# A change to a kernel

A Trainium2 kernel in Tile. Each change is traced through the code before it is run; then its result is given, and at the end why.

## The inputs

From the reference program:

~~~python
D_MODEL = 1024
BATCH = 1
SEQ = 1024
DEPTH = 1
CHUNK = 64
Q_BLOCK = 128
D_MIX = D_MODEL
SB_HEADS = 8
SB_HEAD_DIM = 64
DSA_HEADS = 8
DSA_HEAD_DIM = 64
DSA_KV_RANK = 128
IDX_HEADS = 8
IDX_DIM = 64
DSA_MAX_TOPK = 256
D_FF = 4 * D_MODEL
N_BUCKETS = 32
MAX_DISTANCE = 128
EPS = 1e-6
SB_QKV = 3 * SB_HEADS * SB_HEAD_DIM
DSA_Q = DSA_HEADS * DSA_KV_RANK
DSA_KV = DSA_KV_RANK
IDX_Q = IDX_HEADS * IDX_DIM
IDX_K = IDX_DIM
IDX_W = IDX_HEADS
D_IN_PROJ = SB_QKV + DSA_Q + DSA_KV + IDX_Q + IDX_K + IDX_W
SPLITS = [SB_QKV, SB_QKV + DSA_Q, SB_QKV + DSA_Q + DSA_KV,
          SB_QKV + DSA_Q + DSA_KV + IDX_Q, SB_QKV + DSA_Q + DSA_KV + IDX_Q + IDX_K]
kernel_name = "hybrid_stickbreak_dsa_adaln_trunk"
_drawn_inputs = setup_inputs
def setup_inputs(seed: int = 0) -> dict:
    key = jax.random.key(seed)
    ks = jax.random.split(key, 20)
    f32 = jnp.float32
    def nrm(k, shape, scale):
        return jax.random.normal(k, shape, f32) * scale
    def gain(k, shape):
        return 1.0 + 0.02 * jax.random.normal(k, shape, f32)
    return {
        "x": nrm(ks[0], (BATCH, SEQ, D_MODEL), 1.0),
        "c": nrm(ks[1], (BATCH, D_MODEL), 1.0),
        "w_mod": nrm(ks[2], (DEPTH, D_MODEL, 6 * D_MODEL), 0.5 * D_MODEL ** -0.5),
        "b_mod": nrm(ks[3], (DEPTH, 6 * D_MODEL), 0.02),
        "g_attn": gain(ks[4], (DEPTH, D_MODEL)),
        "w_in": nrm(ks[5], (DEPTH, D_MODEL, D_IN_PROJ), D_MODEL ** -0.5),
        "kv_norm_g": gain(ks[6], (DEPTH, DSA_KV_RANK)),
        "w_uv": nrm(ks[7], (DEPTH, DSA_HEADS, DSA_KV_RANK, DSA_HEAD_DIM), DSA_KV_RANK ** -0.5),
        "g_out_a": gain(ks[8], (DEPTH, SB_HEADS * SB_HEAD_DIM)),
        "g_out_b": gain(ks[9], (DEPTH, DSA_HEADS * DSA_HEAD_DIM)),
        "w_out": nrm(ks[10], (DEPTH, D_MIX, D_MODEL), D_MIX ** -0.5),
        "g_mlp": gain(ks[11], (DEPTH, D_MODEL)),
        "w_up": nrm(ks[12], (DEPTH, D_MODEL, D_FF), D_MODEL ** -0.5),
        "w_down": nrm(ks[13], (DEPTH, D_FF, D_MODEL), D_FF ** -0.5),
        "rel_bias": nrm(ks[14], (N_BUCKETS, DSA_HEADS), 0.2),
        "g_final": gain(ks[15], (D_MODEL,)),
    }
def setup_inputs(seed=0):
    import zlib
    import numpy as np
    out = dict(_drawn_inputs(seed))
    spreads = {}
    factors = {'g_attn': 5.461,
     'kv_norm_g': 8.0,
     'g_out_a': 8.0,
     'g_out_b': 8.0,
     'g_mlp': 6.756,
     'rel_bias': 5.292,
     'g_final': 2.839}
    for name, (base, spread) in spreads.items():
        noise = np.random.default_rng([zlib.crc32(name.encode()), seed]).standard_normal(out[name].shape)
        drawn = base * np.exp(spread * noise) if base else spread * noise
        out[name] = __import__('jax').numpy.asarray(drawn.astype(out[name].dtype))
    for name, factor in factors.items():
        out[name] = (out[name] * factor).astype(out[name].dtype)
    return out
~~~

## The kernel

This version passes the check below.

~~~python
from contextlib import ExitStack
import concourse.bass as bass
import concourse.tile as tile
from concourse import mybir
from concourse.masks import make_identity
from concourse._compat import with_exitstack
F32 = mybir.dt.float32
F32R = mybir.dt.float32r
BF16 = mybir.dt.bfloat16
I32 = mybir.dt.int32
AF = mybir.ActivationFunctionType
OP = mybir.AluOpType
PSUM = bass.MemoryType.PSUM
DRAM = bass.MemoryType.DRAM
P = 128
S = 1024
D = 1024
KT = 8
HD = 64
NB = 8
DFF = 4096
TOPK = 256
EPS = 1e-6
NEG = -1e30
LOW = -3e38
C_Q, C_K, C_V, C_DQ, C_KV, C_IQ, C_IK = 0, 512, 1024, 1536, 2560, 2688, 3200
FFG = 4
DBG = {}
@with_exitstack
def tile_trunk(ctx: ExitStack, tc: tile.TileContext, x, w_mod, w_in, w_uv, w_out, w_up, w_down,
               rel_bias, onehot, cT, b_modT, b_mod, g_attnT, g_mlpT, g_oT, kv_gT, g_final, out):
    nc = tc.nc
    V, A, G, T, SY = nc.vector, nc.scalar, nc.gpsimd, nc.tensor, nc.sync
    def dbg(name, ap):
        if name in DBG:
            SY.dma_start(DBG[name], ap)
    cp = ctx.enter_context(tc.tile_pool(name="const", bufs=1))
    hp = ctx.enter_context(tc.tile_pool(name="hpool", bufs=32))
    wp = ctx.enter_context(tc.tile_pool(name="wpool", bufs=2))
    dp = ctx.enter_context(tc.tile_pool(name="dram", bufs=1, space=DRAM))
    ident = cp.tile([P, P], F32, name="ident")
    make_identity(nc, ident)
    identb = cp.tile([P, P], BF16, name="identb")
    V.tensor_copy(identb, ident)
    ones = cp.tile([P, P], F32, name="ones")
    V.memset(ones, 1.0)
    mhalf = cp.tile([P, 1], F32, name="mhalf")
    V.memset(mhalf, -0.5)
    causal = cp.tile([P, P], BF16, name="causal")
    G.memset(causal, 0.0)
    G.affine_select(out=causal, in_=causal, compare_op=OP.is_gt, fill=NEG, base=0,
                    pattern=[[-1, P]], channel_multiplier=1)
    chunkm = cp.tile([P, P], BF16, name="chunkm")
    V.memset(chunkm, 0.0)
    V.memset(chunkm[0:64, 64:128], NEG)
    modT = cp.tile([P, 48], F32, name="modT")
    bmT = cp.tile([P, 48], F32, name="bmT")
    SY.dma_start(bmT, b_modT)
    gaT = cp.tile([P, 8], F32, name="gaT")
    SY.dma_start(gaT, g_attnT)
    gmT = cp.tile([P, 8], F32, name="gmT")
    SY.dma_start(gmT, g_mlpT)
    goT = cp.tile([P, 8], F32, name="goT")
    SY.dma_start(goT, g_oT)
    kvg = cp.tile([P, 1], F32, name="kvg")
    SY.dma_start(kvg, kv_gT)
    c_sb = cp.tile([P, 8], F32, name="c_sb")
    SY.dma_start(c_sb, cT)
    c_act = cp.tile([P, 8], F32, name="c_act")
    A.activation(c_act, c_sb, AF.Sigmoid)
    V.tensor_tensor(c_act, c_act, c_sb, op=OP.mult)
    def rstd(dst, ss, n):
        G.tensor_scalar(dst, ss, 1.0 / n, EPS, op0=OP.mult, op1=OP.add)
        G.tensor_tensor(dst, dst, mhalf[:, 0:1], op=OP.pow)
    def split(hi, lo, src, hi_eng=None, lo_eng=None):
        if hi_eng is V:
            V.tensor_copy(hi, src)
        else:
            A.activation(hi, src, AF.Copy)
        (lo_eng or V).tensor_tensor(lo, src, hi.bitcast(F32), op=OP.subtract)
    def mm3(ps, ah, al, bh, bl, start, stop):
        T.matmul(ps, ah, bh, start=start, stop=False)
        T.matmul(ps, ah, bl, start=False, stop=False)
        T.matmul(ps, al, bh, start=False, stop=stop)
    scr = {n: dp.tile([P, S], F32, name=f"o_{n}") for n in range(8)}
    biasd = dp.tile([8, 384], F32, name="biasd")
    hTh, hTl = {}, {}
    with ExitStack() as pctx:
        bp = pctx.enter_context(tc.tile_pool(name="bpool", bufs=1))
        pp = pctx.enter_context(tc.tile_pool(name="psb", bufs=1, space=PSUM))
        def ztile(name):
            return pp.tile([P, S], F32, tag="z", bufs=2, name=name)
        def pjtile(name):
            return pp.tile([P, 512], F32, tag="pj", bufs=1, name=name)
        def trtile(name):
            return pp.tile([P, 512], F32, tag="tr", bufs=2, name=name)
        def avtile(name):
            return pp.tile([P, 512], F32, tag="av", bufs=1, name=name)
        xnT = {}
        for hf in range(2):
            xs = []
            for t4 in range(4):
                tt = hf * 4 + t4
                xt = bp.tile([P, D], F32, tag="wk", bufs=4, name=f"x{tt}")
                SY.dma_start(xt, x[tt * P:(tt + 1) * P, :])
                st = bp.tile([P, 2], F32, tag="st", bufs=4, name=f"xst{tt}")
                jk = bp.tile([P, D], BF16, tag="jk", bufs=1, name=f"xjk{tt}")
                A.activation(jk, xt, AF.Square, accum_out=st[:, 0:1])
                rstd(st[:, 1:2], st[:, 0:1], D)
                V.tensor_scalar(xt, xt, st[:, 1:2], None, op0=OP.mult)
                xs.append(xt)
            for kt in range(KT):
                ps = trtile(f"xT{hf}_{kt}")
                for t4 in range(4):
                    T.transpose(ps[:, t4 * P:(t4 + 1) * P], xs[t4][:, kt * P:(kt + 1) * P], ident)
                if hf == 0:
                    xnT[kt] = bp.tile([P, S], F32, tag="qk" if kt < 6 else "kl", bufs=6 if kt < 6 else 2,
                                      name=f"xnT{kt}")
                A.activation(xnT[kt][:, hf * 512:(hf + 1) * 512], ps, AF.Copy)
        wm = w_mod.rearrange("(kt p) n -> p kt n", p=P)
        def mod_cols(ct, eng):
            raw = wp.tile([P, KT, P], F32, tag="wr", bufs=2, name=f"wm{ct}")
            eng.dma_start(raw, wm[:, :, ct * P:(ct + 1) * P])
            return raw
        A1 = cp.tile([P, 8], F32, name="A1")
        for kt in range(KT):
            for ct in (kt, 8 + kt):
                raw = mod_cols(ct, SY)
                ps = avtile(f"pm{ct}")
                for k in range(KT):
                    T.matmul(ps[:, 0:1], raw[:, k, :], c_act[:, k:k + 1], start=k == 0, stop=k == KT - 1)
                V.tensor_tensor(modT[:, ct:ct + 1], ps[:, 0:1], bmT[:, ct:ct + 1], op=OP.add)
            V.scalar_tensor_tensor(A1[:, kt:kt + 1], modT[:, 8 + kt:9 + kt], 1.0, gaT[:, kt:kt + 1],
                                   op0=OP.add, op1=OP.mult)
            for hf in range(2):
                hTh[kt, hf] = hp.tile([P, 512], F32R, tag="h", name=f"hh{kt}_{hf}")
                hTl[kt, hf] = hp.tile([P, 512], F32R, tag="h", name=f"hl{kt}_{hf}")
                src = xnT[kt][:, hf * 512:(hf + 1) * 512]
                A.activation(hTh[kt, hf], src, AF.Identity, bias=modT[:, kt:kt + 1], scale=A1[:, kt:kt + 1])
                V.tensor_scalar(src, src, A1[:, kt:kt + 1], modT[:, kt:kt + 1], op0=OP.mult, op1=OP.add)
                V.tensor_tensor(hTl[kt, hf], src, hTh[kt, hf].bitcast(F32), op=OP.subtract)
        dbg("hTh0", hTh[0, 0].bitcast(F32))
        wi = w_in.rearrange("(kt p) n -> p kt n", p=P)
        def wsplit(src, name, m=P):
            raw = wp.tile([P, KT, P], F32, tag="wr", bufs=2, name=f"wr{name}")
            SY.dma_start(raw[:, :, :m], src)
            hi = wp.tile([P, KT, P], F32R, tag="ws", bufs=4, name=f"wh{name}")
            lo = wp.tile([P, KT, P], F32R, tag="ws", bufs=4, name=f"wl{name}")
            split(hi[:, :, :m], lo[:, :, :m], raw[:, :, :m], A, G)
            return hi, lo
        def proj(ps, w, hf, m=P, c0=0, c1=512):
            hi, lo = w
            for kt in range(KT):
                mm3(ps, hi[:, kt, :m], lo[:, kt, :m], hTh[kt, hf][:, c0:c1], hTl[kt, hf][:, c0:c1],
                    kt == 0, kt == KT - 1)
        w = wsplit(wi[:, :, C_IK:C_IK + 72], "ik", 72)
        ikd = bp.tile([P, S], F32R, tag="qk", bufs=6, name="ikd")
        ikl = bp.tile([P, S], F32R, tag="kl", bufs=2, name="ikl")
        iwT = bp.tile([72, S], F32, tag="qk", bufs=6, name="iwT")
        for hf in range(2):
            cs = slice(hf * 512, hf * 512 + 512)
            ps = pjtile(f"ik{hf}")
            proj(ps[:72], w, hf, 72)
            A.activation(ikd[0:64, cs], ps[0:64], AF.Copy)
            A.activation(ikd[64:128, cs], ps[0:64], AF.Copy)
            A.activation(iwT[64:72, cs], ps[64:72], AF.Copy)
            V.tensor_tensor(ikl[0:64, cs], ps[0:64], ikd[0:64, cs].bitcast(F32), op=OP.subtract)
            V.tensor_tensor(ikl[64:128, cs], ps[0:64], ikd[0:64, cs].bitcast(F32), op=OP.subtract)
        iw = cp.tile([P, NB, 8], F32, name="iw")
        ps = avtile("iwps")
        for b in range(2, NB):
            T.transpose(ps[:, b * 8:b * 8 + 8], iwT[64:72, b * P:(b + 1) * P], ident[64:72, 64:72])
        V.tensor_scalar(iw[:, 2:, :], ps[:, 16:64].rearrange("p (b j) -> p b j", j=8), 8.0 ** -0.5, None, op0=OP.mult)
        widths = {b: P * (b + 1) for b in range(NB)}
        sc = {b: bp.tile([P, widths[b]], F32, name=f"sc{b}") for b in range(2, NB)}
        def stack_q(ps, cs, te, to):
            A.activation(te[0:64, cs], ps[0:64], AF.Copy)
            A.activation(to[64:128, cs], ps[64:128], AF.Copy)
            V.tensor_tensor(te[64:128, cs], ps[0:64], te[0:64, cs].bitcast(F32), op=OP.subtract)
            V.tensor_tensor(to[0:64, cs], ps[64:128], to[64:128, cs].bitcast(F32), op=OP.subtract)
        def qk2(ps, qs, kd, kl, par, qc, n, last):
            r = slice(64 * par, 64 * par + 64)
            for c0 in range(0, n, 512):
                c1 = min(n, c0 + 512)
                T.matmul(ps[:, c0:c1], qs[:, qc], kd[:, c0:c1], start=True, stop=False)
                T.matmul(ps[:, c0:c1], qs[r, qc], kl[r, c0:c1], start=False, stop=last and True)
        for t in range(4):
            w = wsplit(wi[:, :, C_IQ + t * P:C_IQ + (t + 1) * P], f"iq{t}")
            te = bp.tile([P, S], F32R, tag="qk", bufs=6, name=f"iqe{t}")
            to = bp.tile([P, S], F32R, tag="qk", bufs=6, name=f"iqo{t}")
            for hf, c0 in ((0, 256), (1, 0)):
                ps = pjtile(f"iq{t}_{hf}")
                proj(ps[:, c0:512], w, hf, P, c0, 512)
                stack_q(ps[:, c0:512], slice(hf * 512 + c0, hf * 512 + 512), te, to)
            for par, qs in ((0, te), (1, to)):
                j = 2 * t + par
                for b in range(2, NB):
                    n = widths[b]
                    z = ztile(f"iz{j}_{b}")
                    qk2(z, qs, ikd, ikl, par, slice(b * P, (b + 1) * P), n, True)
                    r = bp.tile([P, S], F32, tag="wk", bufs=4, name=f"ir{j}_{b}")
                    A.activation(r[:, :n], z[:, :n], AF.Relu, scale=0.125)
                    if j == 0:
                        V.tensor_scalar(sc[b], r[:, :n], iw[:, b, 0:1], None, op0=OP.mult)
                    else:
                        V.scalar_tensor_tensor(sc[b], r[:, :n], iw[:, b, j:j + 1], sc[b], op0=OP.mult, op1=OP.add)
        for b in range(2, NB):
            V.memset(sc[b][0:64, widths[b] - 64:], LOW)
            dbg(f"sc{b}", sc[b])
        mk = {b: bp.tile([P, widths[b]], BF16, name=f"mk{b}") for b in range(2, NB)}
        groups = [(2, 4, 6), (3, 5, 7)]
        thr, cnt, fb = {}, {}, {}
        for g in range(2):
            thr[g] = cp.tile([P, 3], I32, name=f"thr{g}")
            cnt[g] = cp.tile([P, 3], F32, name=f"cnt{g}")
            fb[g] = cp.tile([P, 3], I32, name=f"fb{g}")
            V.memset(thr[g], 0)
        def count(g, op):
            for j, b in enumerate(groups[g]):
                jk = bp.tile([P, S], BF16, tag="jk", bufs=1, name=f"tk_jk{b}")
                V.tensor_scalar(jk[:, :widths[b]], sc[b], thr[g].bitcast(F32)[:, j:j + 1], 0.5 - TOPK,
                                op0=op, op1=OP.add, accum_out=cnt[g][:, j:j + 1])
        def topk_step(i):
            for g in range(2):
                count(g, OP.is_ge)
                c = cnt[g].bitcast(I32)
                if i == 31:
                    V.tensor_scalar(thr[g], c, 31, 1 << 30, op0=OP.arith_shift_right, op1=OP.bitwise_xor)
                    continue
                V.tensor_scalar(fb[g], c, 31, i, op0=OP.logical_shift_right, op1=OP.logical_shift_left)
                V.scalar_tensor_tensor(thr[g], fb[g], (1 << i) >> 1, thr[g], op0=OP.bitwise_or, op1=OP.bitwise_xor)
        def topk_mask(b):
            g = b % 2
            j = groups[g].index(b)
            n = widths[b]
            t = thr[g].bitcast(F32)[:, j:j + 1]
            eq = bp.tile([P, S], F32, tag="wk", bufs=4, name=f"eq{b}")
            cs = bp.tile([P, S], F32, tag="wk", bufs=4, name=f"cs{b}")
            V.tensor_scalar(eq[:, :n], sc[b], t, None, op0=OP.is_equal)
            V.tensor_tensor_scan(cs[:, :n], eq[:, :n], eq[:, :n], 0.0, op0=OP.add, op1=OP.bypass)
            V.scalar_tensor_tensor(cs[:, :n], cs[:, :n], cnt[g][:, j:j + 1], eq[:, :n], op0=OP.is_le, op1=OP.mult)
            V.scalar_tensor_tensor(cs[:, :n], sc[b], t, cs[:, :n], op0=OP.is_gt, op1=OP.add)
            V.tensor_scalar(mk[b], cs[:, :n], -1.0, -NEG, op0=OP.add, op1=OP.mult)
            dbg(f"mk{b}", mk[b])
        va = {}
        def v_group(g):
            ws = []
            for k2 in range(2):
                raw = wp.tile([P, 4, 256], F32, tag="wr", bufs=2, name=f"wrv{g}_{k2}")
                SY.dma_start(raw, wi[:, 4 * k2:4 * k2 + 4, C_V + g * 256:C_V + (g + 1) * 256])
                hi = wp.tile([P, 4, 256], F32R, tag="ws", bufs=4, name=f"whv{g}_{k2}")
                lo = wp.tile([P, 4, 256], F32R, tag="ws", bufs=4, name=f"wlv{g}_{k2}")
                split(hi, lo, raw, A, G)
                ws.append((hi, lo))
            for t2 in range(4):
                vt = bp.tile([P, 2, 4, P], F32R, tag="va", bufs=5, name=f"va{g}_{t2}")
                ps = pjtile(f"v{g}_{t2}")
                for u in range(2):
                    tt = 2 * t2 + u
                    hf, c0 = tt // 4, (tt % 4) * P
                    for kt in range(KT):
                        hi, lo = ws[kt // 4]
                        mm3(ps[:, u * 256:(u + 1) * 256], hTh[kt, hf][:, c0:c0 + P], hTl[kt, hf][:, c0:c0 + P],
                            hi[:, kt % 4, :], lo[:, kt % 4, :], kt == 0, kt == KT - 1)
                v_split(vt, ps)
                va[g, t2] = vt
        def v_split(vt, ps):
            pv = ps.rearrange("p (u h d) -> p u h d", u=2, h=4)
            A.activation(vt[:, :, :, 0:64], pv, AF.Copy)
            V.tensor_tensor(vt[:, :, :, 64:128], pv, vt[:, :, :, 0:64].bitcast(F32), op=OP.subtract)
        def av_pair(i, w0, w1, vs, hh, ot, par, nm):
            ps = avtile(f"av{nm}_{i}")
            nk = 2 * i + 2
            for k0 in range(0, nk, 2):
                tr = trtile(f"tr{nm}_{i}_{k0}")
                last = k0 + 1 == nk - 1
                for u in range(2):
                    kt = k0 + u
                    if not (last and u == 1):
                        T.transpose(tr[:, u * 256:u * 256 + P], w0[:, kt * P:(kt + 1) * P], ident)
                    T.transpose(tr[:, u * 256 + (0 if last and u else P):][:, :P], w1[:, kt * P:(kt + 1) * P], ident)
                n = 384 if last else 512
                wt = bp.tile([P, 2, 512], F32R, tag="wt", bufs=2, name=f"wt{nm}_{i}_{k0}")
                A.activation(wt[:, 0, :n], tr[:, :n], AF.Copy)
                V.tensor_tensor(wt[:, 1, :n], tr[:, :n], wt[:, 0, :n].bitcast(F32), op=OP.subtract)
                for u in range(2):
                    kt = k0 + u
                    half = last and u == 1
                    dst = ps[:, P:256] if half else ps[:, 0:256]
                    vv = vs[kt // 2][:, kt % 2, hh, :]
                    for l in range(2):
                        rhs = wt[:, l, 256:384] if half else wt[:, l, u * 256:(u + 1) * 256]
                        T.matmul(dst, vv, rhs, start=kt == 0 and l == 0, stop=half and l == 1)
            tmp = bp.tile([64, 256], F32, tag="ot2", bufs=2, name=f"tm{nm}_{i}")
            A.activation(tmp, ps[64:128, 0:256], AF.Copy)
            V.tensor_tensor(ot[64 * par:64 * par + 64, i * 256:(i + 1) * 256], ps[0:64, 0:256], tmp, op=OP.add)
        def sb_project(pr):
            w = wsplit(wi[:, :, C_Q + pr * P:C_Q + (pr + 1) * P], f"q{pr}")
            qe = bp.tile([P, S], F32R, tag="qk", bufs=6, name=f"qe{pr}")
            qo = bp.tile([P, S], F32R, tag="qk", bufs=6, name=f"qo{pr}")
            for hf in range(2):
                ps = pjtile(f"q{pr}_{hf}")
                proj(ps, w, hf)
                stack_q(ps, slice(hf * 512, hf * 512 + 512), qe, qo)
            w = wsplit(wi[:, :, C_K + pr * P:C_K + (pr + 1) * P], f"k{pr}")
            ke = bp.tile([P, S], F32R, tag="qk", bufs=6, name=f"ke{pr}")
            ko = bp.tile([P, S], F32R, tag="qk", bufs=6, name=f"ko{pr}")
            kl = bp.tile([P, S], F32R, tag="kl", bufs=2, name=f"kl{pr}")
            for hf in range(2):
                cs = slice(hf * 512, hf * 512 + 512)
                ps = pjtile(f"k{pr}_{hf}")
                proj(ps, w, hf)
                for r in (0, 64):
                    A.activation(ke[r:r + 64, cs], ps[0:64], AF.Copy)
                    A.activation(ko[r:r + 64, cs], ps[64:128], AF.Copy)
                V.tensor_tensor(kl[0:64, cs], ps[0:64], ke[0:64, cs].bitcast(F32), op=OP.subtract)
                V.tensor_tensor(kl[64:128, cs], ps[64:128], ko[64:128, cs].bitcast(F32), op=OP.subtract)
            return (qe, ke), (qo, ko), kl
        def sb_head(pr, par, qkv, ot):
            q, k = qkv[par]
            kl = qkv[2]
            h = 2 * pr + par
            for i in range(4):
                ws = []
                for b in (2 * i, 2 * i + 1):
                    n = widths[b]
                    z = ztile(f"sz{h}_{b}")
                    qc = slice(b * P, (b + 1) * P)
                    r = slice(64 * par, 64 * par + 64)
                    for c0 in range(0, n, 512):
                        c1 = min(n, c0 + 512)
                        dg = c1 == n
                        T.matmul(z[:, c0:c1], q[:, qc], k[:, c0:c1], start=True, stop=False)
                        T.matmul(z[:, c0:c1], q[r, qc], kl[r, c0:c1], start=False, stop=not dg)
                        if dg:
                            T.matmul(z[:, n - P:n], identb, causal, start=False, stop=True)
                    be = bp.tile([P, S], F32, tag="wk", bufs=4, name=f"be{h}_{b}")
                    m = bp.tile([P, S], F32, tag="wk", bufs=4, name=f"m{h}_{b}")
                    A.activation(m[:, :n], z[:, :n], AF.Sigmoid, scale=-0.125)
                    A.activation(be[:, :n], z[:, :n], AF.Sigmoid, scale=0.125)
                    V.tensor_tensor_scan(m[:, :n][:, ::-1], m[:, :n][:, ::-1], m[:, :n][:, ::-1], 1.0,
                                         op0=OP.mult, op1=OP.bypass)
                    V.tensor_tensor(be[:, :n - 1], be[:, :n - 1], m[:, 1:n], op=OP.mult)
                    ws.append(be)
                g = h // 4
                av_pair(i, ws[0], ws[1], [va[g, t] for t in range(4)], h % 4, ot, par, f"s{h}")
        v_group(0)
        qkv = sb_project(0)
        it = 31
        for pr in range(4):
            nxt = sb_project(pr + 1) if pr < 3 else None
            if pr == 1:
                v_group(1)
            ot = bp.tile([P, S], F32, tag="ot", bufs=1, name=f"ota{pr}")
            for par in range(2):
                for _ in range(4 if pr or par else 8):
                    if it >= 0:
                        topk_step(it)
                        it -= 1
                sb_head(pr, par, qkv, ot)
            SY.dma_start(scr[pr], ot)
            dbg(f"oa{pr}", ot)
            qkv = nxt
        while it >= 0:
            topk_step(it)
            it -= 1
        for g in range(2):
            count(g, OP.is_gt)
            V.tensor_scalar(cnt[g], cnt[g], -1.0, 0.5, op0=OP.mult, op1=OP.add)
        for b in range(2, NB):
            topk_mask(b)
        w = wsplit(wi[:, :, C_KV:C_KV + P], "kv")
        kvh = bp.tile([P, S], F32R, tag="kl", bufs=2, name="kvh")
        kvl = bp.tile([P, S], F32R, tag="kl", bufs=2, name="kvl")
        for hf in range(2):
            cs = slice(hf * 512, hf * 512 + 512)
            ps = pjtile(f"kv{hf}")
            proj(ps, w, hf)
            sq = bp.tile([P, S], F32, tag="wk", bufs=4, name=f"kvsq{hf}")
            A.activation(sq[:, 0:512], ps, AF.Square)
            A.activation(sq[:, 512:], ps, AF.Copy)
            p2 = avtile(f"kvss{hf}")
            T.matmul(p2, ones, sq[:, 0:512], start=True, stop=True)
            rs = bp.tile([P, S], F32, tag="wk", bufs=4, name=f"kvrs{hf}")
            V.tensor_scalar(rs[:, :512], p2, 1.0 / P, EPS, op0=OP.mult, op1=OP.add)
            G.tensor_tensor(rs[:, :512], rs[:, :512], mhalf[:, 0:1].to_broadcast([P, 512]), op=OP.pow)
            V.scalar_tensor_tensor(sq[:, 512:], sq[:, 512:], kvg[:, 0:1], rs[:, :512], op0=OP.mult, op1=OP.mult)
            split(kvh[:, cs], kvl[:, cs], sq[:, 512:])
        dbg("kvh", kvh.bitcast(F32))
        rb = cp.tile([32, 8], F32, name="rb")
        SY.dma_start(rb, rel_bias)
        oh = bp.tile([32, 384], F32, tag="wk", bufs=4, name="oh")
        SY.dma_start(oh, onehot)
        ps = avtile("bias")
        T.matmul(ps[0:8, 0:384], rb, oh, start=True, stop=True)
        fb8 = bp.tile([8, 384], F32, tag="ot2", bufs=2, name="fb8")
        V.tensor_copy(fb8, ps[0:8, 0:384])
        SY.dma_start(biasd, fb8)
        vb = {}
        def vb_group(g):
            raw = wp.tile([P, 4, 64], F32, tag="wr", bufs=2, name=f"wru{g}")
            SY.dma_start(raw, w_uv[4 * g:4 * g + 4].rearrange("h r d -> r h d"))
            hi = wp.tile([P, 4, 64], F32R, tag="ws", bufs=4, name=f"whu{g}")
            lo = wp.tile([P, 4, 64], F32R, tag="ws", bufs=4, name=f"wlu{g}")
            split(hi, lo, raw, A, G)
            hi2, lo2 = hi.rearrange("p h d -> p (h d)"), lo.rearrange("p h d -> p (h d)")
            for t2 in range(4):
                vt = bp.tile([P, 2, 4, P], F32R, tag="va", bufs=5, name=f"vb{g}_{t2}")
                ps = pjtile(f"vb{g}_{t2}")
                for u in range(2):
                    cs = slice((2 * t2 + u) * P, (2 * t2 + u + 1) * P)
                    mm3(ps[:, u * 256:(u + 1) * 256], kvh[:, cs], kvl[:, cs], hi2, lo2, True, True)
                v_split(vt, ps)
                vb[g, t2] = vt
        def ds_project(h):
            w = wsplit(wi[:, :, C_DQ + h * P:C_DQ + (h + 1) * P], f"dq{h}")
            qh = bp.tile([P, S], F32R, tag="qk", bufs=6, name=f"dqh{h}")
            ql = bp.tile([P, S], F32R, tag="qk", bufs=6, name=f"dql{h}")
            for hf in range(2):
                cs = slice(hf * 512, hf * 512 + 512)
                ps = pjtile(f"dq{h}_{hf}")
                proj(ps, w, hf)
                A.activation(qh[:, cs], ps, AF.Copy, scale=P ** -0.5)
                V.scalar_tensor_tensor(ql[:, cs], ps, P ** -0.5, qh[:, cs].bitcast(F32), op0=OP.mult, op1=OP.subtract)
            nb = bp.tile([P, 256], F32, tag="nbias", bufs=2, name=f"nb{h}")
            src = bass.AP(tensor=biasd.tensor, offset=biasd[h:h + 1, 0:1].offset, ap=[[1, P], [1, 256]])
            SY.dma_start(nb, src)
            return qh, ql, nb[:, ::-1]
        def ds_head(h, prj, ot):
            qh, ql, nb = prj
            for i in range(4):
                ws = []
                for b in (2 * i, 2 * i + 1):
                    n = widths[b]
                    z = ztile(f"dz{h}_{b}")
                    qc = slice(b * P, (b + 1) * P)
                    for c0 in range(0, n, 512):
                        c1 = min(n, c0 + 512)
                        mm3(z[:, c0:c1], qh[:, qc], ql[:, qc], kvh[:, c0:c1], kvl[:, c0:c1], True, True)
                    nf = max(0, n - 256)
                    nn = n - nf
                    near = bp.tile([P, 256], F32, tag="near", bufs=2, name=f"nr{h}_{b}")
                    if b == 0:
                        G.tensor_tensor(near[:, :P], nb[:, P:], chunkm, op=OP.add)
                    elif b == 1:
                        G.tensor_copy(near[:, :P], nb[:, :P])
                        G.tensor_tensor(near[:, P:], nb[:, P:], chunkm, op=OP.add)
                    else:
                        G.tensor_tensor(near, nb, mk[b][:, nf:], op=OP.add)
                    st = bp.tile([P, 4], F32, tag="st", bufs=4, name=f"dst{h}_{b}")
                    l = bp.tile([P, S], F32, tag="wk", bufs=4, name=f"dl{h}_{b}")
                    V.tensor_tensor_reduce(l[:, nf:n], z[:, nf:n], near[:, :nn], -1.0, 3e38, OP.add, OP.min, st[:, 0:1])
                    mx = st[:, 0:1]
                    if nf:
                        V.tensor_tensor_reduce(l[:, :nf], z[:, :nf], mk[b][:, :nf], -1.0, mx, OP.add, OP.min, st[:, 1:2])
                        mx = st[:, 1:2]
                    A.activation(l[:, :n], l[:, :n], AF.Exp, bias=mx, scale=-1.0, accum_out=st[:, 2:3])
                    V.reciprocal(st[:, 3:4], st[:, 2:3])
                    V.tensor_scalar(l[:, :n], l[:, :n], st[:, 3:4], None, op0=OP.mult)
                    ws.append(l)
                g = h // 4
                av_pair(i, ws[0], ws[1], [vb[g, t] for t in range(4)], h % 4, ot, h % 2, f"d{h}")
        vb_group(0)
        prj = ds_project(0)
        for h in range(8):
            nxt = ds_project(h + 1) if h < 7 else None
            if h == 2:
                vb_group(1)
            if h % 2 == 0:
                ot = bp.tile([P, S], F32, tag="ot", bufs=1, name=f"otb{h}")
            ds_head(h, prj, ot)
            if h % 2:
                SY.dma_start(scr[4 + h // 2], ot)
                dbg(f"ob{h // 2}", ot)
            prj = nxt
    with ExitStack() as pctx:
        gp = pctx.enter_context(tc.tile_pool(name="gpool", bufs=1))
        pp = pctx.enter_context(tc.tile_pool(name="psc", bufs=1, space=PSUM))
        def ptile(name):
            return pp.tile([P, 512], F32, tag="p1", bufs=4, name=name)
        gate = {}
        for piece, ct0 in ((0, 16), (3, 40)):
            row = gp.tile([P, D], F32, tag="gate", bufs=2, name=f"gate{piece}")
            bm = gp.tile([P, D], F32, tag="of", bufs=2, name=f"gb{piece}")
            SY.dma_start(bm, b_mod[None, ct0 * P:ct0 * P + D].to_broadcast([P, D]))
            acc = gp.tile([P, D], F32, tag="of", bufs=2, name=f"ga{piece}")
            for k in range(KT):
                raw = wp.tile([P, D], F32, tag="wr", bufs=2, name=f"wg{piece}_{k}")
                SY.dma_start(raw, w_mod[k * P:(k + 1) * P, ct0 * P:ct0 * P + D])
                if k == 0:
                    V.tensor_scalar(acc, raw, c_act[:, 0:1], None, op0=OP.mult)
                else:
                    V.scalar_tensor_tensor(acc, raw, c_act[:, k:k + 1], acc, op0=OP.mult, op1=OP.add)
            for hf in range(2):
                cs = slice(hf * 512, hf * 512 + 512)
                ps = ptile(f"pg{piece}_{hf}")
                T.matmul(ps, ones, acc[:, cs], start=True, stop=True)
                V.tensor_tensor(row[:, cs], ps, bm[:, cs], op=OP.add)
            gate[piece] = row
        A2 = cp.tile([P, 8], F32, name="A2")
        ps = ptile("pm2")
        for ct in range(24, 40):
            raw = mod_cols(ct, SY)
            for k in range(KT):
                T.matmul(ps[:, ct - 24:ct - 23], raw[:, k, :], c_act[:, k:k + 1], start=k == 0, stop=k == KT - 1)
        V.tensor_tensor(modT[:, 24:40], ps[:, 0:16], bmT[:, 24:40], op=OP.add)
        V.scalar_tensor_tensor(A2, modT[:, 32:40], 1.0, gmT, op0=OP.add, op1=OP.mult)
        oh_, ol_ = {}, {}
        for g in range(2):
            ots = []
            for t in range(4):
                o = wp.tile([P, S], F32, tag="ws", bufs=4, name=f"of{g}_{t}")
                SY.dma_start(o, scr[4 * g + t])
                ots.append(o)
            for hf in range(2):
                cs = slice(hf * 512, hf * 512 + 512)
                ps = ptile(f"oss{g}_{hf}")
                for t in range(4):
                    sq = gp.tile([P, 512], F32, tag="sq", bufs=2, name=f"osq{g}_{t}_{hf}")
                    A.activation(sq, ots[t][:, cs], AF.Square)
                    T.matmul(ps, ones, sq, start=t == 0, stop=t == 3)
                rs = gp.tile([P, 512], F32, tag="sq", bufs=2, name=f"ors{g}_{hf}")
                V.tensor_scalar(rs, ps, 1.0 / 512, EPS, op0=OP.mult, op1=OP.add)
                G.tensor_tensor(rs, rs, mhalf[:, 0:1].to_broadcast([P, 512]), op=OP.pow)
                for t in range(4):
                    kt = 4 * g + t
                    V.scalar_tensor_tensor(ots[t][:, cs], ots[t][:, cs], goT[:, kt:kt + 1], rs, op0=OP.mult, op1=OP.mult)
                    oh_[kt, hf] = hp.tile([P, 512], F32R, tag="h", name=f"oh{kt}_{hf}")
                    ol_[kt, hf] = hp.tile([P, 512], F32R, tag="h", name=f"ol{kt}_{hf}")
                    split(oh_[kt, hf], ol_[kt, hf], ots[t][:, cs])
        woh, wol = {}, {}
        for kt in range(KT):
            raw = wp.tile([P, D], F32, tag="wr", bufs=2, name=f"wo{kt}")
            SY.dma_start(raw, w_out[kt * P:(kt + 1) * P, :])
            V.tensor_tensor(raw, raw, gate[0], op=OP.mult)
            woh[kt] = gp.tile([P, D], F32R, tag="g4", bufs=16, name=f"woh{kt}")
            wol[kt] = gp.tile([P, D], F32R, tag="g4", bufs=16, name=f"wol{kt}")
            split(woh[kt], wol[kt], raw, A, G)
        x1 = {}
        h2h, h2l = {}, {}
        for hf in range(2):
            xs = []
            for t4 in range(4):
                tt = hf * 4 + t4
                x1[tt] = gp.tile([P, D], F32, name=f"x1_{tt}")
                SY.dma_start(x1[tt], x[tt * P:(tt + 1) * P, :])
                for ch in range(2):
                    cs = slice(ch * 512, ch * 512 + 512)
                    ps = ptile(f"wo{tt}_{ch}")
                    for kt in range(KT):
                        c0 = t4 * P
                        mm3(ps, oh_[kt, hf][:, c0:c0 + P], ol_[kt, hf][:, c0:c0 + P], woh[kt][:, cs], wol[kt][:, cs],
                            kt == 0, kt == KT - 1)
                    V.tensor_tensor(x1[tt][:, cs], ps, x1[tt][:, cs], op=OP.add)
                dbg(f"x1_{tt}", x1[tt])
                st = gp.tile([P, 2], F32, tag="st2", bufs=4, name=f"h2st{tt}")
                xn = wp.tile([P, D], F32, tag="ws", bufs=4, name=f"xn2{tt}")
                A.activation(xn, x1[tt], AF.Square, accum_out=st[:, 0:1])
                rstd(st[:, 1:2], st[:, 0:1], D)
                V.tensor_scalar(xn, x1[tt], st[:, 1:2], None, op0=OP.mult)
                xs.append(xn)
            for kt in range(KT):
                ps = ptile(f"x2T{hf}_{kt}")
                for t4 in range(4):
                    T.transpose(ps[:, t4 * P:(t4 + 1) * P], xs[t4][:, kt * P:(kt + 1) * P], ident)
                h2h[kt, hf] = hp.tile([P, 512], F32R, tag="h", name=f"h2h{kt}_{hf}")
                h2l[kt, hf] = hp.tile([P, 512], F32R, tag="h", name=f"h2l{kt}_{hf}")
                full = gp.tile([P, 512], F32, tag="sq", bufs=2, name=f"h2f{kt}_{hf}")
                A.activation(full, ps, AF.Identity, bias=modT[:, 24 + kt:25 + kt], scale=A2[:, kt:kt + 1])
                split(h2h[kt, hf], h2l[kt, hf], full)
        wu = w_up.rearrange("(kt p) n -> p kt n", p=P)
        gfin = gp.tile([P, D], F32, tag="gate", bufs=2, name="gfin")
        SY.dma_start(gfin, g_final[None, :].to_broadcast([P, D]))
        NG = DFF // P // FFG
        for fg in range(NG):
            uh, ul, wdh, wdl = {}, {}, {}, {}
            for f in range(FFG):
                ft = fg * FFG + f
                wuh, wul = wsplit(wu[:, :, ft * P:(ft + 1) * P], f"up{ft}")
                uh[f] = gp.tile([P, S], F32R, tag="g4", bufs=16, name=f"uh{ft}")
                ul[f] = gp.tile([P, S], F32R, tag="g4", bufs=16, name=f"ul{ft}")
                for hf in range(2):
                    cs = slice(hf * 512, hf * 512 + 512)
                    ps = ptile(f"up{ft}_{hf}")
                    for kt in range(KT):
                        mm3(ps, wuh[:, kt, :], wul[:, kt, :], h2h[kt, hf], h2l[kt, hf], kt == 0, kt == KT - 1)
                    r = gp.tile([P, 512], F32, tag="sq", bufs=2, name=f"r{ft}_{hf}")
                    A.activation(r, ps, AF.Relu)
                    V.scalar_tensor_tensor(r, ps, 0.0, r, op0=OP.max, op1=OP.mult)
                    split(uh[f][:, cs], ul[f][:, cs], r)
                raw = wp.tile([P, D], F32, tag="wr", bufs=2, name=f"wd{ft}")
                SY.dma_start(raw, w_down[ft * P:(ft + 1) * P, :])
                V.tensor_tensor(raw, raw, gate[3], op=OP.mult)
                wdh[f] = gp.tile([P, D], F32R, tag="g4", bufs=16, name=f"wdh{ft}")
                wdl[f] = gp.tile([P, D], F32R, tag="g4", bufs=16, name=f"wdl{ft}")
                split(wdh[f], wdl[f], raw, A, G)
            for tt in range(8):
                for ch in range(2):
                    cs = slice(ch * 512, ch * 512 + 512)
                    ps = pp.tile([P, 512], F32, tag="p2", bufs=4, name=f"dn{fg}_{tt}_{ch}")
                    for f in range(FFG):
                        c0 = tt * P
                        mm3(ps, uh[f][:, c0:c0 + P], ul[f][:, c0:c0 + P], wdh[f][:, cs], wdl[f][:, cs],
                            f == 0, f == FFG - 1)
                    V.tensor_tensor(x1[tt][:, cs], ps, x1[tt][:, cs], op=OP.add)
                if fg == NG - 1:
                    st = gp.tile([P, 2], F32, tag="st2", bufs=4, name=f"fst{tt}")
                    y = gp.tile([P, D], F32, tag="of", bufs=2, name=f"y{tt}")
                    A.activation(y, x1[tt], AF.Square, accum_out=st[:, 0:1])
                    rstd(st[:, 1:2], st[:, 0:1], D)
                    V.scalar_tensor_tensor(y, x1[tt], st[:, 1:2], gfin, op0=OP.mult, op1=OP.mult)
                    SY.dma_start(out[tt * P:(tt + 1) * P, :], y)
def _onehot():
    import math
    import numpy as np
    rel = 127 - np.arange(384, dtype=np.int64)
    n = np.abs(rel)
    nf = np.maximum(n, 8).astype(np.float32)
    large = 8 + (np.log(nf / np.float32(8)) / np.float32(math.log(16.0)) * np.float32(8)).astype(np.int32)
    bucket = np.where(rel > 0, 16, 0) + np.where(n < 8, n, np.minimum(large, 15))
    m = (np.arange(32)[:, None] == bucket[None, :]).astype(np.float32)
    m[15] -= 1.0
    return m
def _layouts(i):
    import numpy as np
    cols = lambda a: np.asarray(a).reshape(-1, 128).T
    return {
        "x": np.asarray(i["x"])[0], "w_mod": np.asarray(i["w_mod"])[0], "w_in": np.asarray(i["w_in"])[0],
        "w_uv": np.asarray(i["w_uv"])[0], "w_out": np.asarray(i["w_out"])[0], "w_up": np.asarray(i["w_up"])[0],
        "w_down": np.asarray(i["w_down"])[0], "rel_bias": np.asarray(i["rel_bias"]), "onehot": _onehot(),
        "cT": cols(i["c"]), "b_modT": cols(i["b_mod"]), "b_mod": np.asarray(i["b_mod"])[0],
        "g_attnT": cols(i["g_attn"]), "g_mlpT": cols(i["g_mlp"]),
        "g_oT": np.concatenate([cols(i["g_out_a"]), cols(i["g_out_b"])], axis=1),
        "kv_gT": cols(i["kv_norm_g"]), "g_final": np.asarray(i["g_final"]),
    }
def kernel(**inputs):
    import numpy as _np
    import concourse.bacc as _bacc
    import concourse.tile as _tile
    from concourse import mybir as _mybir
    from concourse.bass_utils import run_bass_kernel_spmd as _run
    nc = _bacc.Bacc("TRN2", target_bir_lowering=False, num_devices=1)
    arrays, args = {}, {}
    for name, a in _layouts(inputs).items():
        a = _np.ascontiguousarray(a)
        arrays[f"in_{name}_dram"] = a
        args[name] = nc.dram_tensor(f"in_{name}_dram", a.shape, _mybir.dt.from_np(a.dtype), kind="ExternalInput").ap()
    o = nc.dram_tensor("out_0_dram", (S, D), _mybir.dt.float32, kind="ExternalOutput").ap()
    with _tile.TileContext(nc) as tc:
        tile_trunk(tc, out=o, **args)
    r = _run(nc, [arrays], core_ids=[0])
    return r.results[0]["out_0_dram"].reshape(1, S, D)
~~~

## The check

Each version is built for the chip and then run in the instruction-level simulator with its race detector on. The run must end, and the outputs must be finite and agree with the reference within bounds. A version can fail by a data race, a semaphore race, a deadlock, NaN or inf, wrong values, a read of memory that it has not written, or a refusal by the build. The simulator fills memory that was never written with NaN and refuses most reads of bytes that still belong to an earlier tile. Tile gives a tile its slot at its first write; tiles of one tag take their slots in the order in which the code first writes them, while other ready work may be reordered; a deadlock over slots is found when the kernel is built.

## Change 1, to the kernel above

~~~diff
--- before.py
+++ after.py
@@ -72,6 +72,15 @@
     def rstd(dst, ss, n):
         G.tensor_scalar(dst, ss, 1.0 / n, EPS, op0=OP.mult, op1=OP.add)
         G.tensor_tensor(dst, dst, mhalf[:, 0:1], op=OP.pow)
+    def row_rstd(ps, cols, sqs, n, st):
+        nt = sqs[0].shape[1] // P
+        for j in range(nt):
+            for t, sq in enumerate(sqs):
+                T.matmul(cols[:, j:j + 1], sq[:, j * P:(j + 1) * P], ones[:, 0:1], start=t == 0, stop=t == len(sqs) - 1)
+        V.tensor_scalar(st[:, 0:nt], cols[:, 0:nt], 1.0 / n, EPS, op0=OP.mult, op1=OP.add)
+        G.tensor_tensor(st[:, 0:nt], st[:, 0:nt], mhalf[:, 0:1].to_broadcast([P, nt]), op=OP.pow)
+        for j in range(nt):
+            T.matmul(ps[:, j * P:(j + 1) * P], st[:, j:j + 1].to_broadcast([P, P]), ident, start=True, stop=True)
     def split(hi, lo, src, hi_eng=None, lo_eng=None):
         if hi_eng is V:
             V.tensor_copy(hi, src)
@@ -379,12 +388,10 @@
             sq = bp.tile([P, S], F32, tag="wk", bufs=4, name=f"kvsq{hf}")
             A.activation(sq[:, 0:512], ps, AF.Square)
             A.activation(sq[:, 512:], ps, AF.Copy)
-            p2 = avtile(f"kvss{hf}")
-            T.matmul(p2, ones, sq[:, 0:512], start=True, stop=True)
-            rs = bp.tile([P, S], F32, tag="wk", bufs=4, name=f"kvrs{hf}")
-            V.tensor_scalar(rs[:, :512], p2, 1.0 / P, EPS, op0=OP.mult, op1=OP.add)
-            G.tensor_tensor(rs[:, :512], rs[:, :512], mhalf[:, 0:1].to_broadcast([P, 512]), op=OP.pow)
-            V.scalar_tensor_tensor(sq[:, 512:], sq[:, 512:], kvg[:, 0:1], rs[:, :512], op0=OP.mult, op1=OP.mult)
+            st = bp.tile([P, 4], F32, tag="st", bufs=4, name=f"kvst{hf}")
+            rs = pjtile(f"kvrs{hf}")
+            row_rstd(rs, avtile(f"kvss{hf}"), [sq[:, 0:512]], P, st)
+            V.scalar_tensor_tensor(sq[:, 512:], sq[:, 512:], kvg[:, 0:1], rs, op0=OP.mult, op1=OP.mult)
             split(kvh[:, cs], kvl[:, cs], sq[:, 512:])
         dbg("kvh", kvh.bitcast(F32))
         rb = cp.tile([32, 8], F32, name="rb")
@@ -514,14 +521,14 @@
                 ots.append(o)
             for hf in range(2):
                 cs = slice(hf * 512, hf * 512 + 512)
-                ps = ptile(f"oss{g}_{hf}")
+                sqs = []
                 for t in range(4):
-                    sq = gp.tile([P, 512], F32, tag="sq", bufs=2, name=f"osq{g}_{t}_{hf}")
+                    sq = gp.tile([P, 512], F32, tag="g4", bufs=16, name=f"osq{g}_{t}_{hf}")
                     A.activation(sq, ots[t][:, cs], AF.Square)
-                    T.matmul(ps, ones, sq, start=t == 0, stop=t == 3)
-                rs = gp.tile([P, 512], F32, tag="sq", bufs=2, name=f"ors{g}_{hf}")
-                V.tensor_scalar(rs, ps, 1.0 / 512, EPS, op0=OP.mult, op1=OP.add)
-                G.tensor_tensor(rs, rs, mhalf[:, 0:1].to_broadcast([P, 512]), op=OP.pow)
+                    sqs.append(sq)
+                rs = ptile(f"ors{g}_{hf}")
+                st = gp.tile([P, 4], F32, tag="st4", bufs=2, name=f"ost{g}_{hf}")
+                row_rstd(rs, ptile(f"oss{g}_{hf}"), sqs, 512, st)
                 for t in range(4):
                     kt = 4 * g + t
                     V.scalar_tensor_tensor(ots[t][:, cs], ots[t][:, cs], goT[:, kt:kt + 1], rs, op0=OP.mult, op1=OP.mult)
~~~

### Trace

1. The hunks, in order.
- Hunk 1 adds `row_rstd`: column-sum matmuls into `cols[:, j:j+1]`, a VectorE scale into `st`, a GpSimd pow on `st`, and broadcast matmuls into `ps`.
- Hunk 2 (kv norm) drops `p2` and the SBUF `rs` (tag "wk"). It adds `st` [128,4] (tag "st", bufs 4) and `rs` in PSUM (tag "pj", bufs 1), and passes an "av" tile as `cols`.
- Hunk 3 (output norm) moves `sq` from tag "sq" (bufs 2) to "g4" (bufs 16). `rs` becomes a "p1" PSUM tile, `cols` is a second "p1" tile, and `st` [128,4] gets the new tag "st4" (bufs 2).

2. Arithmetic of `row_rstd`. A matmul computes lhsT.T @ rhs. With lhsT = `sq[:, j*P:(j+1)*P]` ([feature, token]) and rhs = `ones[:, 0:1]`, `cols[m, j]` is the sum over features for token j*128+m. `sqs[0].shape[1]` is 512, so nt = 4 and j = 0..3 covers columns 0:128 up to 384:512. In the second stage lhsT[k, m] = st[k, j] and rhs = `ident`, so out[m, n] = st[n, j]. Column j*128+n of `rs` holds the rstd of token j*128+n on every partition, the layout the old `rs` had. The divisors are P = 128 for kv and 512 = 4 × 128 for the output groups, as before. The function is unchanged.

3. Do the groups sharing one bank in `cols` spoil each other? The Trainium skill, page "PSUM — Partial Sum Buffer", states that a first matmul clears the written-bits of the whole bank on its quadrants but leaves the data, and it warns against two groups open at once. Here j is the outer loop. For hunk 3, j=0 runs t=0..3 into column 0 and stops; j=1 then starts, clearing column 0's bit while its sum stays; j=3 closes last. Matmuls complete in program order, so no group is open when the next starts. In `rs`, each of four matmuls has `start=True, stop=True` on its own 128 columns, so nothing accumulates there.

4. Writers before readers. `cols[:, 0:nt]` is read only over columns 0..3, each written on 128 partitions (M = 128). `st[:, 0:4]` is written whole by `V.tensor_scalar` before the pow. `rs` gets 4 × 128 = 512 columns before `scalar_tensor_tensor` reads it. `ones` and `ident` are written at the top. No read meets unwritten bytes.

5. Slots in hunk 2: can `rs` take the single "pj" slot while `ps` is needed? At hf=0, `ps = pjtile("kv0")` is read by `A.activation(sq[:, 0:512], ps, AF.Square)` and `A.activation(sq[:, 512:], ps, AF.Copy)`, and by nothing later. Neither reader depends on `rs`, so `kv0` releases and `kvrs0` takes the slot at its first broadcast matmul. Its last reader is `V.scalar_tensor_tensor(sq[:, 512:], sq[:, 512:], kvg[:, 0:1], rs, ...)`, which needs `sq`, `kvg` and `rs`. At hf=1, `kv1` waits for that reader, and its matmuls follow in code order. The first-write order is kv0, kvrs0, kv1, kvrs1, then `vb0_0`. The "av" tile `kvss{hf}` is released after the VectorE scale. The chain has no cycle.

6. Slots in hunk 3. Tag "p1", 4 slots: `ors` is named first, but `oss` is written first, so the first-write order is oss0_0, ors0_0, oss0_1, ors0_1, up to ors1_1. `oss` ends at the scale; `ors` ends after four `scalar_tensor_tensor` reads. `ors` is first written after that scale, so one slot is needed at a time, well under four. Tag "g4": four `osq` tiles must live together, and 16 are made in all. `woh0`/`wol0` are the 17th and 18th tiles, and they wait for osq tiles whose readers are the `cols` matmuls, which depend on nothing from `woh`. All 16 `woh`/`wol` eventually hold slots, as the w_out matmuls need. Tag "st4" holds one tile per trip. This closes without a deadlock.

7. Operands by engine.
- GpSimd touches `st` and `mhalf` only, both in SBUF.
- `V.tensor_scalar` reads `cols` from PSUM, one input.
- Both `scalar_tensor_tensor` calls now have in0 in SBUF, `rs` in PSUM and the pointer scalar in SBUF. The same PSUM page allows VectorE one tensor input from PSUM, and there is exactly one.
- All matmul operands are F32 on both sides; outputs are 1 or 128 columns within a bank.
- `st[:, j:j+1].to_broadcast([P, P])` as the stationary operand has pattern [[row,128],[0,128]]. Dim 0 steps one row, and the later step of 0 stays inside the partition. Whether the build accepts a zero-step stationary operand, the Trainium skill does not say. This point stays open.

8. The "g4" move: does it mix dtypes harmfully? `osq` is F32 [128,512], 2 KiB per partition; the slots are sized by `woh` [128,1024] F32R at 4 KiB, so the tag does not grow. Each `osq` is written and read as F32 under its own name, and each later F32R tile is fully written by `split` before a matmul reads it. Tag "ws" already carries F32 `of{g}_{t}` beside F32R `wh`, and dtype belongs to the tile, not the slot.

9. Space. "st" was already sized by `dst` [128,4]. "st4" adds two small padded slots. "sq" remains for `full` and `r`. PSUM in the first phase stays z 4 + pj 1 + tr 2 + av 1 = 8 banks; in the second, p1 4 + p2 4 = 8. The exact SBUF total is not formed here; the growth is tens of bytes per partition.

10. Ordering and removed waits. No manual semaphore is added or removed; Tile derives waits from tile accesses. VectorE writes `st`, GpSimd reads and rewrites it, TensorE reads it: plain tracked dependencies. The two removed GpSimd ops carried only the edge to the old `rs` reader, replaced by the edge from TensorE's writes to PSUM `rs`. `cols` is last read by the VectorE scale, and the first write of `rs` depends on that scale through the pow, so the two are never live together. All new matmuls use K = 128, so no row-tile writes share a bank.

11. Values. Mean squares plus EPS are positive, so the pow is finite. The broadcast multiplies rstd by 1 and adds zeros in fp32 accumulation, the same F32 matmul path that produced the sums before. Any rounding is small and acts as a common per-token factor on kv and on the head outputs. The top-k scores `sc` do not depend on these norms, so no selection flips.

12. Weighing. No fault is certain on any schedule. The riskiest new tracked access is the write of `kvrs{hf}` into the single "pj" slot, closed by `A.activation(sq[:, 512:], ps, AF.Copy)`, which moves the projection to SBUF before `rs` is written. The shared-bank sums are closed by `for j in range(nt)` being the outer loop. The remaining risk is a build refusal of the zero-step stationary operand, which no printed line shows. The forecast is a pass.

Verdict before the run: it passes the check (chance of passing: 80 in 100).

### Result

The version passed the check.

## Why change 1 passed

A near version read memory that it had not written, or went out of bounds:

~~~text
RuntimeError: Attempt to read data for sbuf tensor kvh_4613 (id: 715) accessed memory that's potentially conflicting with
  - kl2_2485 (line 317, id: 369)
~~~

From that version to this one:

~~~diff
--- before.py
+++ after.py
@@ -390,8 +390,8 @@
             A.activation(sq[:, 512:], ps, AF.Copy)
             st = bp.tile([P, 4], F32, tag="st", bufs=4, name=f"kvst{hf}")
-        rs = pjtile(f"kvrs{hf}")
-        row_rstd(rs, avtile(f"kvss{hf}"), [sq[:, 0:512]], P, st)
-        V.scalar_tensor_tensor(sq[:, 512:], sq[:, 512:], kvg[:, 0:1], rs, op0=OP.mult, op1=OP.mult)
-        split(kvh[:, cs], kvl[:, cs], sq[:, 512:])
+            rs = pjtile(f"kvrs{hf}")
+            row_rstd(rs, avtile(f"kvss{hf}"), [sq[:, 0:512]], P, st)
+            V.scalar_tensor_tensor(sq[:, 512:], sq[:, 512:], kvg[:, 0:1], rs, op0=OP.mult, op1=OP.mult)
+            split(kvh[:, cs], kvl[:, cs], sq[:, 512:])
         dbg("kvh", kvh.bitcast(F32))
         rb = cp.tile([32, 8], F32, name="rb")
~~~

The change replaces a per-half norm body with `row_rstd`, and the kv body must run once per `hf`, since `cs` covers only 512 of the 1024 columns of `kvh` and `kvl`. In this version `rs = pjtile(f"kvrs{hf}")`, the `row_rstd` call, the scaling and `split(kvh[:, cs], kvl[:, cs], sq[:, 512:])` sit inside `for hf in range(2)`, so 0:512 and 512:1024 are both written.

In the near version these four lines ran once after the loop, with `cs` left at 512:1024. Columns 0:512 of `kvh` were never written under that name, and a later read, likely `kvh[:, cs]` in `vb_group(0)` at columns 0:128, met older bytes. The message names them: `kvh_4613` against `kl2_2485`. Tag "kl" has 2 slots and carries xnT6, xnT7, ikl, kl0 to kl3, kvh, kvl; `kl3` is the other recent tile, so `kvh` took the slot of `kl2`. The rule comes from the code and the message: for most reads, the simulator wants every byte read to be written under the tile's own name. On a chip those columns would hold stale data (not run).

The other risks close too: `A.activation(sq[:, 512:], ps, AF.Copy)` frees the single "pj" slot, and the outer `for j in range(nt)` ends each sum before the next start in the bank.

The trace in hindsight. Step 5 decided it, running hf=0 and hf=1 with `kvrs{hf}` written on each trip, together with step 3 on the shared bank. Step 4 checked writers only for `cols`, `st`, `rs`, `ones` and `ident`; the trace never stated that `split(kvh[:, cs], ...)` covers both halves, which is the line the near version broke. The pass settles step 7's open point for the build and the simulator: the zero-step stationary operand is accepted; on the chip it is not run. It also settles the SBUF total that step 9 did not form, and the rounding claim of step 11.

To carry over. When a diff rewrites the body of a per-half loop, check from the indentation that the line writing the output slice (here `split(kvh[:, cs], ...)`) runs on every trip, and list the column ranges written against those later read under that tile's name.
